# A change to a kernel

A Trainium2 kernel in raw Bass. Each change is traced through the code before it is run; then its result is given, and at the end why.

## The inputs

From the reference program:

~~~python
D_MODEL = 1024
BATCH = 1
SEQ = 256
DEPTH = 2
N_MIXERS = 2
N_A_LAYERS = (DEPTH + 1) // 2
N_B_LAYERS = DEPTH // 2
NORM_EPS = 1e-6
A_WIDTH = 2 * D_MODEL
A_GROUPS = 8
A_CHUNK = 128
A_GROUP_DIM = A_WIDTH // A_GROUPS
B_HEADS = 4
B_KEY_DIM = D_MODEL // 2
B_VAL_DIM = D_MODEL
B_HEAD_K = B_KEY_DIM // B_HEADS
B_HEAD_V = B_VAL_DIM // B_HEADS
B_GATE_RANK = 16
B_GATE_NORM = 16.0
B_CHUNK = 64
B_PROJ = 2 * B_KEY_DIM + 2 * B_VAL_DIM + B_GATE_RANK
P_HEADS = 8
P_NKEYS = 128
P_EXPERTS = P_NKEYS * P_NKEYS
P_QDIM = 256
P_HALF = P_QDIM // 2
P_TOPK = 16
P_BLOCK = 128
kernel_name = "hybrid_gmlp_gla_peer_trunk"
_drawn_inputs = setup_inputs
def setup_inputs(seed: int = 0) -> dict:
    key = jax.random.key(seed)
    ks = jax.random.split(key, 24)
    f32 = jnp.float32
    def nrm(k, shape, scale):
        return jax.random.normal(k, shape, f32) * scale
    return {
        "x": nrm(ks[0], (BATCH, SEQ, D_MODEL), 1.0),
        "norm_mix": 1.0 + nrm(ks[1], (DEPTH, D_MODEL), 0.02),
        "norm_ffn": 1.0 + nrm(ks[2], (DEPTH, D_MODEL), 0.02),
        "final_norm": 1.0 + nrm(ks[3], (D_MODEL,), 0.02),
        "a_w_in": nrm(ks[4], (N_A_LAYERS, D_MODEL, 2 * A_WIDTH), D_MODEL ** -0.5),
        "a_b_in": nrm(ks[5], (N_A_LAYERS, 2 * A_WIDTH), 0.02),
        "a_ln_g": 1.0 + nrm(ks[6], (N_A_LAYERS, A_WIDTH), 0.02),
        "a_ln_b": nrm(ks[7], (N_A_LAYERS, A_WIDTH), 0.02),
        "a_w_s": nrm(ks[8], (N_A_LAYERS, A_GROUPS, A_CHUNK, A_CHUNK), A_CHUNK ** -0.5),
        "a_b_s": 1.0 + nrm(ks[9], (N_A_LAYERS, A_GROUPS, A_CHUNK), 0.02),
        "a_w_out": nrm(ks[10], (N_A_LAYERS, A_WIDTH, D_MODEL), A_WIDTH ** -0.5),
        "b_w_in": nrm(ks[11], (N_B_LAYERS, D_MODEL, B_PROJ), D_MODEL ** -0.5),
        "b_w_g2": nrm(ks[12], (N_B_LAYERS, B_GATE_RANK, B_KEY_DIM), B_GATE_RANK ** -0.5),
        "b_b_g": nrm(ks[13], (N_B_LAYERS, B_KEY_DIM), 0.02),
        "b_norm": 1.0 + nrm(ks[14], (N_B_LAYERS, B_HEAD_V), 0.02),
        "b_w_out": nrm(ks[15], (N_B_LAYERS, B_VAL_DIM, D_MODEL), B_VAL_DIM ** -0.5),
        "p_w_q": nrm(ks[16], (DEPTH, D_MODEL, P_HEADS * P_QDIM), D_MODEL ** -0.5),
        "p_k1": nrm(ks[17], (DEPTH, P_NKEYS, P_HALF), P_HALF ** -0.5),
        "p_k2": nrm(ks[18], (DEPTH, P_NKEYS, P_HALF), P_HALF ** -0.5),
        "p_u": nrm(ks[19], (DEPTH, P_EXPERTS, D_MODEL), D_MODEL ** -0.5),
        "p_v": nrm(ks[20], (DEPTH, P_EXPERTS, D_MODEL), P_HEADS ** -0.5),
    }
def setup_inputs(seed=0):
    import zlib
    import numpy as np
    out = dict(_drawn_inputs(seed))
    spreads = {}
    factors = {'final_norm': 2.986, 'b_b_g': 6.669, 'b_norm': 3.887}
    for name, (base, spread) in spreads.items():
        noise = np.random.default_rng([zlib.crc32(name.encode()), seed]).standard_normal(out[name].shape)
        drawn = base * np.exp(spread * noise) if base else spread * noise
        out[name] = __import__('jax').numpy.asarray(drawn.astype(out[name].dtype))
    for name, factor in factors.items():
        out[name] = (out[name] * factor).astype(out[name].dtype)
    return out
~~~

## The kernel

This version passes the check below. Parts that the changes do not touch are left out, as marked.

~~~python
from contextlib import ExitStack
import numpy as np
import concourse.bass as bass
from concourse import mybir
F32 = mybir.dt.float32
F32R = mybir.dt.float32r
BF16 = mybir.dt.bfloat16
U32 = mybir.dt.uint32
U8 = mybir.dt.uint8
ALU = mybir.AluOpType
ACT = mybir.ActivationFunctionType
AX = mybir.AxisListType
P = 128
D = 1024
KB = D // P
T = 256
TT = T // P
TILE = 1024
BANK = 512
EPS = 1e-6
A_WIDTH = 2048
A_GROUPS = 8
A_GDIM = A_WIDTH // A_GROUPS
A_BLOCKS = 2 * A_WIDTH // TILE
YB = A_WIDTH // P
B_HEADS = 4
B_HK = 128
B_HV = 256
# ... lines 29 to 33 left out
NK = 128
TOPK = 16
# ... lines 36 to 63 left out
RAW_SLOTS = 4
# ... lines 65 to 67 left out
N_AIN = A_BLOCKS * KB
N_AOUT = YB
AOUT_PLACE = (18, 20, 8, 11, 12, 0, 1, 2, 3, 4, 5, 6, 7)
AOUT_ORDER = (2, 3, 4, 0, 1) + tuple(range(5, 16))
EARLY_PLACE = (22, 24, 19, 23, 26, 27, 28, 29, 18, 20, 21, 25)
# ... lines 73 to 78 stand in the diff
AIN = 0
AOUT = AIN + N_AIN
SPLIT_TILES = AOUT + N_AOUT
HEADS_AHEAD = 2
# ... lines 83 to 138 left out
def trunk(nc, t, out):
    with ExitStack() as ctx:
        def sb(name, shape, dt=F32, align=32):
            return ctx.enter_context(nc.sbuf_tensor(name, shape, dt, align_bytes=align))
        def sem(name):
            return ctx.enter_context(nc.semaphore(name))
        ident = sb("ident", [P, P], align=64)[:, :]
        consts = sb("consts", [P, P + TOPK], align=64)
        tri16, iota = consts[:, 0:P], consts[:, P:P + TOPK]
        keysT = sb("keysT", [P, 2, 2, NK])
# ... lines 149 to 152 left out
        (scores,) = overlay([("scores", [P, TT, P_ROWS, NK], F32)])
        tile_hi = [sb(f"tile_hi{s}", [P, TILE], F32R) for s in range(SPLIT_SLOTS)]
        tile_lo = [sb(f"tile_lo{s}", [P, TILE], F32R) for s in range(SPLIT_SLOTS)]
        (hT,) = overlay([("hT", [P, KB, T], F32)])
# ... lines 157 to 159 left out
        (qT, diag) = overlay([("qT", [P, Q_SLOTS, T], F32), ("diag", [P, DIAGS, P], F32)])
        hT_lo = sb("hT_lo", [P, KB, T], F32R)
        x = sb("x", [P, TT, D])
        hn = sb("hn", [P, TT, D])
        gain_row = sb("gain_row", [P, D])
        ids = sb("ids", [P, TT, P_HEADS, TOPK], U32)
        gate = sb("gate", [P, TT, P_HEADS, TOPK])
        dots = sb("dots", [P, 2, TOPK])
        acted = sb("acted", [P, 2, TOPK])
        topv = sb("topv", [P, TT, 2, TOPK])
        topi = sb("topi", [P, TT, 2, TOPK], U32)
        topi16 = sb("topi16", [P, TT, 2, TOPK], BF16)
# ... lines 172 to 179 stand in the diff
        gate_diag = sb("gate_diag", [P, 2 * BATCH, P])
        places = overlay([(f"row{s}", [P, 2 * D], F32) for s in range(ROW_SLOTS)])
        rows = [places[s] for s in SLOT_PLACE]
        def wide(place, name, shape, dt=F32):
# ... lines 184 to 194 left out
        square_rest = wide(9, "square_rest", [P, TILE])
# ... lines 196 to 225 left out
        held = [scores[:, 1, 0:P_HEADS, :].rearrange("p a b -> p (a b)"), last_wide, scores[:, 1, P_HEADS:P_ROWS, :].rearrange("p a b -> p (a b)")]
        held += held_late
        kept = [sb(f"kept{i}", [P, TILE]) for i in range(len(KEPT) - len(KEPT_PLACE))]
        aout += kept[:N_AOUT - len(AOUT_PLACE)]
        kept += [kept_late for kept_late in kept_wide]
        masks = sb("masks", [P, B_LEVELS + 1, P], U8)
        bnorm_row = sb("bnorm_row", [P, B_HV])
# ... lines 233 to 239 stand in the diff
        sumsq = sb("sumsq", [P, TT, 2])
        meansq = sb("meansq", [P, TT])
        rms = sb("rms", [P, TT])
        rstd = sb("rstd", [P, TT])
# ... lines 244 to 248 left out
        add_weight = sb("add_weight", [P, 2])
        half_ids = sb("half_ids", [P, 2, LAST], U32)
        twice = sb("twice", [P, 2, LAST])
# ... lines 252 to 261 stand in the diff
        x_turned, gain_cols_loaded, x_rms_ready = sem("x_turned"), sem("gain_cols_loaded"), sem("x_rms_ready")
        b_in_loaded = [sem(f"b_in_loaded{k}") for k in range(2)]
        ln_g_loaded = sem("ln_g_loaded")
# ... lines 265 to 269 left out
        x_ready = {i: sem(f"x_ready{i}") for i in range(1, 5)}
# ... lines 271 to 274 left out
        hn_ready = {i: sem(f"hn_ready{i}") for i in range(1, 5)}
        hn_turned = {i: sem(f"hn_turned{i}") for i in range(1, 4)}
        hT_ready, hT_copied = sem("hT_ready"), sem("hT_copied")
# ... lines 278 to 287 left out
        query_used = sem("query_used")
        q_copied = [sem(f"q_copied{l}") for l in range(2)]
        scores_done = [sem(f"scores_done{l}") for l in range(2)]
        scores_copied = [sem(f"scores_copied{l}") for l in range(2)]
# ... lines 292 to 305 left out
        def x_block(kb):
            return psum[:, 4 + kb // 2, kb % 2 * T:(kb % 2 + 1) * T]
        def query_tile(c):
# ... lines 309 to 316 stand in the diff
            return aout[n - AOUT], *aout_ready(n - AOUT)
        def row_turn(n):
            return 16 * (n // ROW_SLOTS + 1)
        block = ctx.enter_context(nc.Block())
        @block.sync
        def _(sp):
            sp.dma_start(ident, t["ident"]).then_inc(ident_loaded, 16)
# ... lines 324 to 327 left out
            def stage(name, first, start, end):
                count = first + start - RAW_SLOTS + 1
                with sp.Fori(start // RAW_SLOTS, end // RAW_SLOTS) as i:
                    for s in range(RAW_SLOTS):
                        sp.wait_ge(lo_ready, i * RAW_SLOTS + (count + s - start))
# ... lines 333 to 357 left out
            for i in KEPT_LATE:
# ... lines 359 to 363 left out
                else:
                    place = EARLY_PLACE.index(KEPT_PLACE[i - len(KEPT) + len(KEPT_PLACE)]) + RAW_SLOTS
                    sp.wait_ge(query_used, QUERIES.index((place, None)) + 1)
                sp.dma_start(kept[i][:, :], t[name][c]).then_inc(kept_loaded, 16)
            for m, (name, c, h) in enumerate(WEIGHTS):
                if m < RAW_SLOTS:
                    sp.wait_ge(query_used, QUERIES.index((m, 1)) + 1)
# ... lines 371 to 373 left out
                if m == PLACE["b_rv", N_BRV - 1, 0]:
                    sp.wait_ge(shifted, P_HEADS + 4)
                    sp.wait_ge(query_used, len(QUERIES))
# ... lines 377 to 385 left out
            for b in range(2 * TT):
                h, cols = b // 2, slice(b % 2 * BANK, b % 2 * BANK + BANK)
                sp.wait_ge(hn_ready[4], b + 1)
                sp.dma_start(out[h][:, cols], hn[:, h, cols]).then_inc(stored, 16)
# ... lines 390 to 462 left out
        def _(act):
            def hi_at(n):
                tile, loaded, count = split_tile(n)
                act.wait_ge(loaded, count)
# ... lines 467 to 470 left out
                act.activation(tile_hi[split_slot(n)][:, :], tile[:, :], ACT.Copy).then_inc(hi_ready, 1)
            def square(i, h, rest=None):
                for half in range(2):
                    cols = slice(half * BANK, (half + 1) * BANK)
                    act.wait_ge(x_ready[i], 2 * h + half + 1)
                    act.activation(hn[:, h, cols] if rest is None else rest[:, cols], x[:, h, cols], ACT.Square, scale=D ** -0.5,
                                   accum_out=sumsq[:, h, half:half + 1]).then_inc(squares[i], 1)
# ... lines 478 to 481 left out
            def turned(dst, ready, copied, first, bank):
                for half in range(2):
                    act.wait_ge(ready, first + half + 1)
                    act.activation(dst[:, 4 * half:4 * half + 4, :], psum[:, bank + half, :].rearrange("p (a b) -> p a b", a=4),
                                   ACT.Copy).then_inc(copied, 1)
            def spread_x(kb):
                act.wait_ge(x_turned, kb // 2 + 1)
                act.activation(hT_hi[:, kb, :], x_block(kb), ACT.Copy, scale=gain_cols[:, 0, kb:kb + 1]).then_inc(hT_hi_ready, 1)
            def square_x(h):
                act.activation(hn[:, h, :], x[:, h, :], ACT.Square, accum_out=sumsq[:, h, 0:1]).then_inc(squares[0], 1)
# ... lines 492 to 499 left out
            def a_gelu(j, h):
                act.wait_ge(ain_biased, 2 * TT * j + 2 * h + 2)
                if j < 2:
                    z = zv[:, h, j * TILE:(j + 1) * TILE]
                    act.activation(z, z, ACT.Gelu, accum_out=v_sum[:, h, j:j + 1]).then_inc(ain_gelu, 1)
                else:
                    z = zu[:, h, (j - 2) * TILE:(j - 1) * TILE]
                    act.activation(z, z, ACT.Gelu).then_inc(ain_gelu, 1)
            def copy_y(part, h):
                for c in (2 * part, 2 * part + 1):
                    act.wait_ge(y_turned, 4 * part + 2 * h + c % 2 + 1)
                    dst, ready = (yT_hi[part], yT_hi_ready) if h == 0 else (yT_other[part], yT_other_ready)
                    act.activation(dst[:, 4 * (c % 2):4 * (c % 2) + 4, :],
                                   psum[:, 4 * part + 2 * h + c % 2, :].rearrange("p (a b) -> p a b", a=4), ACT.Copy).then_inc(ready, 1)
# ... lines 514 to 532 left out
                    copy_y(0, n - AOUT + 1)
            a_gelu(3, 0)
            for n in range(AOUT + 2, SPLIT_TILES):
                hi_at(n)
# ... lines 537 to 551 stand in the diff
                    act.activation(qT[:, c % Q_SLOTS, :], psum[:, c % 2, 0:T], ACT.Copy).then_inc(q_copied[0], 1)
                else:
                    act.activation(qT[:, (c - 1) % Q_SLOTS:(c - 1) % Q_SLOTS + 2, h * P:(h + 1) * P],
# ... lines 555 to 560 stand in the diff
                        ins = act.activation(scores[:, half, c:c + 2, :].rearrange("p a b -> p (a b)"), psum[:, 2 + s % 2, half * T:(half + 1) * T],
                                             ACT.Copy, scale=rstd[:, 0:1] if half == 0 else 1.0)
                    ins.then_inc(scores_copied[0], 1)
                elif h == 0:
                    act.wait_ge(rstd_ready, 1)
                    act.activation(scores[:, 0, c:c + 2, :].rearrange("p a b -> p (a b)"), psum[:, s % 2, T:2 * T], ACT.Copy,
                                   scale=rstd[:, 0:1]).then_inc(scores_copied[0], 1)
                else:
                    act.activation(scores[:, 1, c:c + 2, :].rearrange("p a b -> p (a b)"), psum[:, s % 2, T:2 * T], ACT.Copy).then_inc(scores_copied[0], 1)
            def head_queries(h, g):
                j = query_number(h, g)
                for c in (2 * g, 2 * g + 1):
# ... lines 573 to 578 left out
                    if j >= 2:
                        act.wait_ge(scores_done[1], j - 1)
                    act.activation(qT[:, 2 * (j % 2) + c % 2, 0:P], psum[:, query_bank(j) + c % 2, 0:P], ACT.Copy).then_inc(q_copied[1], 1)
            def head_scores(h, g):
                j = query_number(h, g)
                act.wait_ge(scores_done[1], j + 1)
                if h == 1:
                    act.wait_ge(shifted, 2 * P_HEADS + g + 1)
                act.activation(scores[:, 0, 2 * g:2 * g + 2, :].rearrange("p a b -> p (a b)"), psum[:, score_bank(j), 0:T],
                               ACT.Copy).then_inc(scores_copied[1], 1)
# ... lines 589 to 594 left out
            def gelu(n, many):
                _, h, g, k = group_of(n)
                act.wait_ge(dotted, n + many)
                act.activation(acted[:, n // TOPK % 2, k:k + many], dots[:, n // TOPK % 2, k:k + many], ACT.Gelu).then_inc(gelu_done, 1)
                gelus[0] += 1
            def spread_gate(n):
# ... lines 601 to 605 left out
                act.activation(gate_diag[:, m % (2 * BATCH), :], ident, ACT.Copy, scale=gate[:, h, g, k:k + 1]).then_inc(gate_spread, 1)
            def weigh(n):
# ... lines 608 to 613 left out
                act.activation(diag[:, m % DIAGS, :], gate_diag[:, m % (2 * BATCH), :], ACT.Copy, scale=acted[:, n // TOPK % 2, k:k + 1]).then_inc(diag_ready, 1)
            def copy_gain(number, bank):
                for d in range(2):
                    act.wait_ge(gain_spread, 2 * number + d + 1)
                    act.activation(gain_row[:, d * BANK:(d + 1) * BANK], psum[:, bank + d, :], ACT.Copy, scale=16.0).then_inc(gain_copied, 1)
            def mix(h, w):
# ... lines 620 to 624 left out
                if w == TURNED:
                    act.wait_ge(gla_loaded, 16 * N_GLA)
                    for half in range(2):
                        act.wait_ge(hn_turned[2], 2 * h + half + 1)
# ... lines 629 to 632 left out
                if w == LOW_RANK + 2:
                    act.wait_ge(ones_made, 1)
                    act.wait_ge(glr_done, h + 1)
                    act.activation(g_lrT[0:B_RANK, :], psum[0:B_RANK, base, 0:P], ACT.Copy).then_inc(glr_copied, 1)
                c = (w - FIRST_QK - 2) // 2
                if (w - FIRST_QK) % 2 == 0 and 0 <= c < N_BQK:
                    act.wait_ge(weight_used, PLACE["b_qk", c, h] + 1)
                    src = psum[:, c % 4, c // 4 * P:(c // 4 + 1) * P]
                    if c < B_HEADS:
                        act.activation(gq[:, c, :], src, ACT.Copy, scale=float(B_HK) ** -0.5).then_inc(qk_copied, 1)
                    else:
                        act.activation(gk[:, c - B_HEADS, :], src, ACT.Copy).then_inc(qk_copied, 1)
# ... lines 645 to 647 left out
                if w == DECAY_Z + 1:
                    act.wait_ge(la_abs, h + 1)
                    act.activation(z_tmp, z_tmp, ACT.Exp, scale=-1.0).then_inc(la_exp, 1)
                    act.wait_ge(la_exp, h + 1)
                    act.activation(z_tmp, z_tmp, ACT.Ln, bias=1.0).then_inc(la_ln, 1)
                if w == CUMSUM + 2:
                    act.wait_ge(gcum_done, h + 1)
                    act.activation(gcum[:, :, :].rearrange("p a b -> p (a b)"), psum[:, base, :], ACT.Copy).then_inc(gcum_copied, 1)
# ... lines 656 to 664 left out
                if w == FIRST_RV + 2 * N_BRV:
                    act.wait_ge(weight_used, PLACE["b_rv", N_BRV - 1, h] + 1)
                    for half in range(2):
                        act.activation(bv[:, h, half * BANK:(half + 1) * BANK], psum[:, base + half, :], ACT.Copy).then_inc(bv_copied, 1)
                if w == SIGMOID:
                    act.wait_ge(weight_used, PLACE["b_rv", KB - 1, h] + 1)
                    act.wait_ge(level_done, level_number(h, B_LEVELS))
                    for half in range(2):
                        act.activation(bo[:, half * BANK:(half + 1) * BANK], psum[:, half, :], ACT.Sigmoid).then_inc(sig_done, 1)
# ... lines 674 to 689 left out
                if w == X_TURN + 2:
                    turned(hT_query, hn_turned[3], hT_query_ready, 2 * h, 2)
            def queries(at, place):
                for h, g, first in place:
                    if at == first + 3:
# ... lines 695 to 702 stand in the diff
            for n in range(BATCH):
                if not is_added(n):
                    spread_gate(n)
            for n in range(0, 2 * ROWS, BATCH):
# ... lines 707 to 743 left out
        def _(dve):
# ... lines 745 to 750 left out
            def did(ins):
                ins.then_inc(dve_chain, 1)
                chain[0] += 1
                return chain[0]
            def after(number):
                dve.wait_ge(dve_chain, number)
            def add_sums(i, h, first_bank, ended):
                for half in range(2):
                    dve.wait_ge(*ended[half])
                    part = x[:, h, half * BANK:(half + 1) * BANK]
                    dve.tensor_tensor(part, psum[:, first_bank + half, :], part, ALU.add).then_inc(x_ready[i], 1)
            def add_eps(i, h):
                dve.wait_ge(squares[i], 2 * h + 1)
                dve.tensor_scalar(meansq[:, h:h + 1], sumsq[:, h, 0:1], EPS, None, ALU.add).then_inc(eps_added[i], 1)
            def scale(i, h, load):
                dve.wait_ge(rms_ready[i], h + 1)
                after(did(dve.reciprocal(rstd[:, h:h + 1], rms[:, h:h + 1])))
                if load < len(gain_loaded) - 2:
                    dve.wait_ge(gain_loaded[load], 16)
                else:
                    dve.wait_ge(gain_copied, 2 * (load - len(gain_loaded) + 2) + 2)
                for half in range(2):
                    cols = slice(half * BANK, (half + 1) * BANK)
# ... lines 774 to 786 left out
            def a_bias(j, banks):
                dve.wait_ge(tile_used, (j + 1) * KB)
                dve.wait_ge(b_in_loaded[j // 2], 16)
                for b in banks:
                    h, cols = b // 2, (j % 2) * TILE + (b % 2) * BANK
                    z = zv if j < 2 else zu
                    after(x_scaled[0])
                    dve.scalar_tensor_tensor(z[:, h, cols:cols + BANK], psum[:, 4 * (j % 2) + b, :], x_rstd[:, h:h + 1],
                                             b_in[j // 2][:, cols:cols + BANK], ALU.mult, ALU.add).then_inc(ain_biased, 1)
            v_shifted, x_scaled = {}, []
            def shift_v(h, c):
                cols = slice(c * TILE, (c + 1) * TILE)
# ... lines 799 to 802 left out
            def scale_v(h, c):
                cols = slice(c * TILE, (c + 1) * TILE)
# ... lines 805 to 869 left out
            def top_first(lists, values, places):
                many = range(len(lists))
                n8 = [did(dve.max(values[r][:, 0:8], lists[r])) for r in many]
# ... lines 873 to 878 left out
            def top_second(lists, values, places):
                many = range(len(lists))
                n8 = [did(dve.max(values[r][:, 8:16], lists[r])) for r in many]
# ... lines 882 to 888 left out
            def choose_first(j):
                l, h, g, _ = group_of(j * TOPK)
                if l == 0:
                    dve.wait_ge(scores_copied[0], score_set(h, g) + 1)
                else:
                    dve.wait_ge(scores_copied[1], query_number(h, g) + 1)
# ... lines 895 to 917 left out
            def choose_fourth(j):
# ... lines 919 to 934 left out
                full = [P, 2, TOPK, TOPK]
# ... lines 936 to 942 left out
                if j == GROUPS - 1:
                    end = slice(TOPK - LAST, TOPK)
                    for part in range(2):
                        after(did(dve.tensor_scalar(twice[:, part, :], numbers[:, h, 1, end], 2.0, float(part), ALU.mult, ALU.add)))
                        did(dve.scalar_tensor_tensor(half_ids[:, part, :], numbers[:, h, 0, end], 2.0 * NK, twice[:, part, :], ALU.mult, ALU.add))
                new = slice(TOPK // 2 if j == 0 else 0, TOPK)
                dve.scalar_tensor_tensor(ids[:, h, g, new], numbers[:, h, 0, new], float(NK), numbers[:, h, 1, new],
                                         ALU.mult, ALU.add).then_inc(ids_ready, 1)
            def choose_early():
# ... lines 952 to 960 stand in the diff
                square = [P, half, half]
                sums = did(dve.tensor_tensor(cand[:, 0, 0:half * half].rearrange("p (a b) -> p a b", a=half),
                                             topv[:, 0, 0, 0:half].unsqueeze(2).broadcast_to(square),
                                             topv[:, 0, 1, 0:half].unsqueeze(1).broadcast_to(square), ALU.add))
                after(n8[1])
                did(dve.tensor_copy(topi16[:, 0, :, 0:half], topi[:, 0, :, 0:half]))
                after(sums)
                after(did(dve.max(candv[:, 0, 0:8], cand[:, 0, 0:half * half])))
# ... lines 969 to 979 stand in the diff
                dve.scalar_tensor_tensor(ids[:, 0, 0, 0:half], numbers[:, 0, 0, 0:half], float(NK), numbers[:, 0, 1, 0:half],
                                         ALU.mult, ALU.add).then_inc(first_ids_ready, 1)
            def choose_rest():
                lists, values, _ = score_lists(0)
                after(chain[0])
                for r in range(2):
                    did(dve.match_replace(lists[r], values[r][:, 0:8], lists[r], LOWEST))
# ... lines 987 to 989 left out
            def gates(j):
# ... lines 991 to 994 left out
                dve.tensor_scalar(gate[:, h, g, :], gate[:, h, g, :], head_inv[:, h:h + 1], None, ALU.mult).then_inc(gates_ready, 1)
            def dot(n):
# ... lines 997 to 1000 left out
                dve.scalar_tensor_tensor(u, u, 1.0, hn[:, h, :], ALU.mult, ALU.mult, accum_out=dots[:, n // TOPK % 2, k:k + 1]).then_inc(dotted, 1)
            def last_weight(n):
# ... lines 1003 to 1007 left out
                dve.tensor_tensor(add_weight[:, m % 2:m % 2 + 1], gate[:, h, g, k:k + 1], acted[:, n // TOPK % 2, k:k + 1], ALU.mult).then_inc(added_weight, 1)
            def add_last(n, width):
# ... lines 1010 to 1013 left out
                dve.scalar_tensor_tensor(x[:, 1, 0:width], rows[n % ROW_SLOTS][:, D:D + width], add_weight[:, m % 2:m % 2 + 1], x[:, 1, 0:width],
                                         ALU.mult, ALU.add).then_inc(row_added, 1)
            def add_row(n):
# ... lines 1017 to 1022 left out
                dve.tensor_tensor(add_weight[:, m % 2:m % 2 + 1], gate[:, h, g, k:k + 1], acted[:, n // TOPK % 2, k:k + 1], ALU.mult).then_inc(added_weight, 1)
# ... lines 1024 to 1026 left out
                dve.scalar_tensor_tensor(x[:, h, :], rows[n % ROW_SLOTS][:, D:2 * D], add_weight[:, m % 2:m % 2 + 1], x[:, h, :],
                                         ALU.mult, ALU.add).then_inc(row_added, 1)
# ... lines 1029 to 1044 left out
            def decayed(h, L):
                dve.wait_ge(decay_ready, (B_LEVELS + 1) * h + L)
                dve.wait_ge(qk_copied, 2 * B_HEADS * (h + 1))
                if L == 1:
                    if h == 0:
                        dve.tensor_tensor(k_last[:, :, :], gk[:, :, :], ed[1][:, :, :], ALU.mult).then_inc(qk_decayed, 1)
# ... lines 1051 to 1056 left out
                dve.tensor_tensor(ke[L % 2][:, :, :], gk[:, :, :], ed[L % 2][:, :, :], ALU.mult).then_inc(qk_decayed, 1)
# ... lines 1058 to 1069 left out
            def mix(h, w):
# ... lines 1071 to 1076 left out
                if w == SCALED:
                    dve.wait_ge(rms_ready[2], h + 1)
                    after(did(dve.reciprocal(rstd[:, h:h + 1], rms[:, h:h + 1])))
                    for half in range(2):
                        cols = slice(half * BANK, (half + 1) * BANK)
                        dve.tensor_scalar(hn[:, h, cols], x[:, h, cols], rstd[:, h:h + 1], None, ALU.mult).then_inc(hn_ready[2], 1)
# ... lines 1083 to 1096 left out
                if w == SILU:
                    dve.wait_ge(sig_done, 2 * h + 2)
                    dve.wait_ge(level_done, level_number(h, B_LEVELS + 1))
                    for half in range(2):
                        cols = slice(half * BANK, (half + 1) * BANK)
                        dve.tensor_tensor(br[:, cols], psum[:, half, :], bo[:, cols], ALU.mult).then_inc(br_gated, 1)
                    dve.wait_ge(br_gated, 2 * h + 2)
                    r3 = br[:, :].rearrange("p (g v) -> p g v", g=B_HEADS)
                    dve.tensor_tensor(r3, r3, bnorm_row[:, :].unsqueeze(1).broadcast_to([P, B_HEADS, B_HV]), ALU.mult).then_inc(silu_done, 1)
                if w == OUT + 5:
                    dve.wait_ge(o_squares, h + 1)
                    dve.tensor_scalar(head_ms[:, 1, :], head_ms[:, 0, :], 1.0 / B_HV, EPS, ALU.mult, ALU.add).then_inc(o_ms, 1)
                if w == O_SCALED:
# ... lines 1110 to 1112 left out
                    for d in range(B_HEADS):
                        cols = slice(d * B_HV, (d + 1) * B_HV)
                        dve.scalar_tensor_tensor(bo[:, cols], psum[:, d // 2, (d % 2) * B_HV:(d % 2 + 1) * B_HV],
                                                 head_ms[:, 3, d:d + 1], br[:, cols], ALU.mult, ALU.mult).then_inc(o_ready, 1)
# ... lines 1117 to 1120 left out
                if w == X_TURN:
                    scale(3, h, 1)
                if w == NEXT_CHOICE:
                    choose_first((2 + h) * P_HEADS)
                if w == NEXT_CHOICE + 1:
                    choose_second((2 + h) * P_HEADS)
                if w == NEXT_CHOICE + 2:
                    choose_third((2 + h) * P_HEADS)
# ... lines 1129 to 1151 stand in the diff
                dot(n)
                _, h, g, k = group_of(n)
                w = n % PICKS
                j = n // TOPK + 1
                if n == SUM_ADD:
                    add_sums(1, 1, 2, [(sums_done, 3), (sums_done, 4)])
                if n == SUM_EPS:
                    add_eps(1, 1)
                if n == SUM_SCALE:
# ... lines 1161 to 1167 stand in the diff
                    mix(n // PICKS - 1, w)
                if n >= 3 * PICKS:
                    if w == SUMS:
                        dve.wait_ge(row_added, added_rows(3 * PICKS))
                        add_sums(4, 0, 4, [(row_used, product_rows(3 * PICKS))] * 2)
                    if w == ROOT:
                        add_eps(4, 0)
# ... lines 1175 to 1199 left out
        def _(pe):
            def product(o, a, b, start=False, stop=False):
                return pe.matmul(o, a, b, start=start, stop=stop, skip_group_check=True)
            def moving_tile(slot, ready, rest_ready, first_bank, a_hi, a_lo, start, stop, a_lo_ready=None, bank_free=None):
                pe.wait_ge(hi_ready, ready)
                for a, first in ((a_hi, start), (a_lo, False)):
                    if a is a_lo and a_lo_ready is not None:
                        pe.wait_ge(*a_lo_ready)
                    for h in range(TT):
                        cols = slice(h * P, (h + 1) * P)
# ... lines 1210 to 1214 left out
                for h in range(TT):
                    cols = slice(h * P, (h + 1) * P)
# ... lines 1217 to 1219 left out
            def half_tile(n, a_hi, a_lo, start):
                w_hi, w_lo = tile_hi[split_slot(n)], tile_lo[split_slot(n)]
                pe.wait_ge(hi_ready, n + 1)
                for a, first in ((a_hi, start), (a_lo, False)):
                    for d in range(2):
                        product(psum[:, d, :], a, w_hi[:, d * BANK:(d + 1) * BANK], start=first)
                pe.wait_ge(lo_ready, n + 1)
                for d in range(2):
                    ins = product(psum[:, d, :], a_hi, w_lo[:, d * BANK:(d + 1) * BANK])
                ins.then_inc(tile_used, 1)
# ... lines 1230 to 1235 stand in the diff
                        product(psum[:, d, :], a_hi, w_hi[:, cols])
                        product(psum[:, d, :], a_lo, w_hi[:, cols])
                        pe.wait_ge(lo_ready, n + i + 1)
                        ins = product(psum[:, d, :], a_hi, w_lo[:, cols], stop=i == 1)
                    ins.then_inc(sums_done, 1)
            def other_tile(c, columns=(0, 1)):
                pe.wait_ge(*aout_ready(c))
                pe.wait_ge(yT_other_ready, 2 if c < KB else 4)
                for d in columns:
                    ins = product(psum[:, 2 + d, :], yT_other[c // KB][:, c % KB, :], aout[c][:, d * BANK:(d + 1) * BANK], start=c == 0, stop=c == YB - 1)
                    if c == YB - 1:
                        ins.then_inc(sums_done, 1)
                if 1 in columns and c < YB - 1:
                    ins.then_inc(other_used, 1)
            def turn(src, first_bank, blocks):
                for b in range(blocks):
                    ins = pe.transpose(psum[:, first_bank + b // 4, (b % 4) * P:(b % 4 + 1) * P], src[:, b * P:(b + 1) * P], ident)
                return ins
            def turn_half(i, h, bank):
                for half in range(2):
# ... lines 1256 to 1263 stand in the diff
                    if kb == 0:
                        pe.wait_ge(x_loaded[h], 16)
                    ins = pe.transpose(x_block(kb)[:, h * P:(h + 1) * P], x[:, h, kb * P:(kb + 1) * P], ident)
# ... lines 1267 to 1277 left out
            def turn_y(part, h):
                for c in (2 * part, 2 * part + 1):
                    pe.wait_ge(y_ready, 8 * part + 4 * h + 4)
                    turn(zu[:, h, c * BANK:(c + 1) * BANK], 4 * part + 2 * h + c % 2, 4).then_inc(y_turned, 1)
# ... lines 1282 to 1304 left out
            last_half_tiles(AOUT + YB - 2, [(yT_hi1[:, kb, :], yT_lo1[:, kb, :]) for kb in (KB - 2, KB - 1)])
            def query(i):
                c, h = QUERIES[i]
                w, loaded, count = query_tile(c)
                s = i // 2
                pe.wait_ge(loaded, count)
                if h != 0:
# ... lines 1312 to 1317 stand in the diff
                    pe.wait_ge(q_copied[0], s + 2 * ALONE - 1)
                elif s >= 2:
# ... lines 1320 to 1329 stand in the diff
                if s in (ALONE + 2, ALONE + 3):
                    pe.wait_ge(scores_copied[0], s - 1)
                for part in range(2):
                    for half in range(TT) if h is None else (h,):
                        o = psum[:, 2 + s % 2, half * T + part * NK:half * T + (part + 1) * NK] if h is None else psum[:, s % 2, T + part * NK:T + (part + 1) * NK]
                        ins = product(o, qT[:, (c + part) % Q_SLOTS, half * P:(half + 1) * P], keysT[:, 0, part, :], start=True, stop=True)
                ins.then_inc(scores_done[0], 1)
            def weight(name, c, h):
                if (name, c) in HELD:
                    i = HELD.index((name, c))
                    pe.wait_ge(held_loaded[HELD_LOADS[i]], 16 * HELD_LOADS.count(HELD_LOADS[i]))
# ... lines 1341 to 1348 left out
            def columns(name, c, h, src, o, first=None):
# ... lines 1350 to 1352 left out
                ins.then_inc(weight_used if first is None else first, 1)
# ... lines 1354 to 1359 left out
            def head_query(h, g, part):
                j = query_number(h, g)
                pe.wait_ge(hT_query_ready, 2 * h + 2)
                pe.wait_ge(q_copied[1], 2 * j)
                if j == 6:
                    pe.wait_ge(bv_copied, 4)
                if j == 8:
                    pe.wait_ge(scores_copied[1], 8)
# ... lines 1368 to 1372 left out
            def head_scores(h, g):
                j = query_number(h, g)
                pe.wait_ge(q_copied[1], 2 * j + 2)
                if j >= 2:
                    pe.wait_ge(scores_copied[1], j - 1)
# ... lines 1378 to 1380 left out
                ins.then_inc(scores_done[1], 1)
# ... lines 1382 to 1393 left out
            def mix(h, w):
# ... lines 1395 to 1404 left out
                if (w - FIRST_QK) % 2 == 0 and 0 <= c < N_BQK:
                    if c == 0 and h == 0:
                        pe.wait_ge(scores_copied[0], len(QUERIES) // 2)
                    if c == 0 and h == 1:
                        pe.wait_ge(q_copied[1], 2 * HEADS_EARLY)
                    if c == 2 and h == 1:
                        pe.wait_ge(scores_copied[1], HEADS_EARLY)
# ... lines 1412 to 1414 left out
                if w == LOW_LOG:
                    pe.wait_ge(glr_copied, h + 1)
                    pe.wait_ge(ones_made, 1)
                    product(psum[:, base + 1, :], g_lrT[:, :], w_g2, start=True, stop=True).then_inc(la_done, 1)
# ... lines 1419 to 1446 left out
                if w == O_TURN:
                    for half in range(2):
                        pe.wait_ge(o_ready, B_HEADS * h + 2 * half + 2)
                        turn(bo[:, half * BANK:(half + 1) * BANK], 2 + half, KB // 2).then_inc(o_turned, 1)
                kb = (w - FIRST_BOUT) // 2
                if (w - FIRST_BOUT) % 2 == 0 and 0 <= kb < N_BOUT:
                    pe.wait_ge(oT_ready, 2 * h + 2)
                    if h == 1:
                        pe.wait_ge(scores_copied[1], P_HEADS - 1)
# ... lines 1456 to 1458 left out
            def spread_gain(number, bank):
                pe.wait_ge(gain_loaded[len(gain_loaded) - 2 + number], 16)
                for d in range(2):
                    product(psum[:, bank + d, :], tri16[0:1, :], gain_row[0:1, d * BANK:(d + 1) * BANK], start=True, stop=True).then_inc(gain_spread, 1)
            def queries(at, place):
                for h, g, first in place:
                    if at in (first, first + 1):
# ... lines 1466 to 1480 stand in the diff
            turn_y(1, 1)
            for c in range(7, len(AOUT_PLACE)):
                other_tile(c)
            query(2)
            query(3)
            for n in range(2 * ROWS):
                l, h, _, _ = group_of(n)
                w = n % PICKS
                if not is_added(n):
                    m = product_rows(n)
                    pe.wait_ge(diag_ready, m + 1)
                    if l == 1 and w == 0:
                        pe.wait_ge(x_ready[3], 2 * h + 2)
# ... lines 1494 to 1521 left out
def _layout(i):
    a = {k: np.asarray(v) for k, v in i.items()}
    def moving(w, blocks):
        kb = w.shape[0] // P
# ... lines 1526 to 1533 left out
    r = {
# ... lines 1535 to 1540 left out
        "w_sT": a["a_w_s"][0].transpose(2, 0, 1),
        "b_sT": a["a_b_s"][0].T,
        "gains": np.stack([a[k][l] for l in range(2) for k in ("norm_mix", "norm_ffn")] + [a["final_norm"]]),
        "keysT": np.stack([np.stack([a[k][l].T for k in ("p_k1", "p_k2")], axis=1) for l in range(2)], axis=1),
# ... lines 1545 to 1551 stand in the diff
        "ident": np.eye(P, dtype=np.float32),
        "consts": np.concatenate([(s <= tk) / 16.0, np.broadcast_to(np.arange(TOPK), (P, TOPK))], axis=1).astype(np.float32),
        "masks": np.stack(masks, axis=1).astype(np.uint8),
    }
# ... lines 1556 to 1569 left out
~~~

## The check

Each version is built for the chip and then run in the instruction-level simulator with its race detector on. The run must end, and the outputs must be finite and agree with the reference within bounds. A version can fail by a data race, a semaphore race, a deadlock, NaN or inf, wrong values, a read of memory that it has not written, or a refusal by the build. The simulator fills memory that was never written with NaN and refuses most reads of bytes that still belong to an earlier tile.

## Change 1, to the kernel above

~~~diff
--- before.py
+++ after.py
@@ -73,6 +73,7 @@
 SLOT_PLACE = (7, 8, 4, 5, 6, 0, 1, 2, 3)
 SLOT_TILES = (0, 0, 3, 4, 5, 7, 9, 11, 13)
 N_WQ = P_ROWS
+AOUT_ALONE = 4
 N_BQK = 2 * B_KEY // P
 N_BRV = 2 * KB
 N_BOUT = KB
@@ -172,8 +173,8 @@
         cand = sb("cand", [P, TT, CANDS])
         candv = sb("candv", [P, TT, TOPK])
         candpos = sb("candpos", [P, TT, TOPK], U32)
-        part1 = sb("part1", [P, TT, TOPK], U32)
-        part2 = sb("part2", [P, TT, TOPK], U32)
+        parts = sb("parts", [P, 2, TT, TOPK], U32)
+        part1, part2 = parts[:, 0, :, :], parts[:, 1, :, :]
         pos = sb("pos", [P, TT, 2, TOPK], BF16)
         look = sb("look", [P, 2, TOPK, TOPK], BF16)
         numbers = sb("numbers", [P, TT, 2, TOPK])
@@ -233,7 +234,7 @@
         w_g2 = qT[0:G_ROWS, :, P:T]
         w_g = sb("w_g", [P, KB, B_RANK])
         g_lrT = sb("g_lrT", [G_ROWS, P])
-        gain_cols = sb("gain_cols", [P, 2, KB])
+        gain_cols = sb("gain_cols", [P, 3, KB])
         x_rstd = sb("x_rstd", [P, TT])
         head_ms = sb("head_ms", [P, 4, B_HEADS])
         b_sT = sb("b_sT", [P, A_GROUPS])
@@ -252,10 +253,10 @@
         psum = ctx.enter_context(nc.psum_tensor("psum", [P, 8, BANK], F32))
         raw_loaded = [sem(f"raw_loaded{s}") for s in range(RAW_SLOTS)]
         hi_ready, lo_ready, tile_used = sem("hi_ready"), sem("lo_ready"), sem("tile_used")
-        aout_loaded = [sem(f"aout_loaded{c}") for c in range(KB)] + [sem(f"aout_pair_loaded{c}") for c in range(KB // 2)]
+        aout_loaded = [sem(f"aout_loaded{c}") for c in range(AOUT_ALONE)] + [sem(f"aout_pair_loaded{c}") for c in range((YB - AOUT_ALONE) // 2)]
         other_used = sem("other_used")
         gain_spread, gain_copied = sem("gain_spread"), sem("gain_copied")
-        gain_applied, rstd_ready, first_ids_ready = sem("gain_applied"), sem("rstd_ready"), sem("first_ids_ready")
+        hT_shared, first_score, first_copied, rstd_ready, first_ids_ready = sem("hT_shared"), sem("first_score"), sem("first_copied"), sem("rstd_ready"), sem("first_ids_ready")
         ident_loaded, consts_loaded = sem("ident_loaded"), sem("consts_loaded")
         x_loaded = [sem(f"x_loaded{h}") for h in range(TT)]
         gain_loaded = [sem(f"gain_loaded{i}") for i in range(3)]
@@ -309,8 +310,10 @@
             if RAW_SLOTS <= c < RAW_SLOTS + EARLY_Q:
                 return early_q[c - RAW_SLOTS], early_loaded, 16 * EARLY_Q
             return raw[c], raw_loaded[c], 16 * (N_AIN // RAW_SLOTS + 1)
+        def first_block(kb):
+            return psum[:, (4, 5, 2, 3)[kb // 2], kb % 2 * P:(kb % 2 + 1) * P]
         def aout_ready(c):
-            return (aout_loaded[c], 16) if c < KB else (aout_loaded[KB + (c - KB) // 2], 32)
+            return (aout_loaded[c], 16) if c < AOUT_ALONE else (aout_loaded[AOUT_ALONE + (c - AOUT_ALONE) // 2], 32)
         def split_tile(n):
             if n < AOUT:
                 return raw[n % RAW_SLOTS], raw_loaded[n % RAW_SLOTS], loads(n)
@@ -537,15 +540,21 @@
                 if n == AOUT + 5:
                     copy_y(1, 0)
             act.preload_act_table(ACT.Sqrt)
-            square(1, 0, square_rest)
-            turned(hT[:, :, 0:P], hn_turned[1], hT_copied, 0, 4)
+            for half in range(2):
+                act.wait_ge(hn_turned[1], 2 * half + 1)
+                for kb in (4 * half, 4 * half + 1):
+                    act.activation(hT[:, kb, 0:P], first_block(kb), ACT.Copy, scale=gain_cols[:, 2, kb:kb + 1]).then_inc(hT_copied, 1)
+                if half == 0:
+                    square(1, 0, square_rest)
             root(1, 0)
-            a_gelu(3, 1)
             def copy_query(i):
                 c, h = QUERIES[i]
-                if h is not None and c % 2 == 0:
+                if h is not None and c % 2 == 0 and i > 0:
                     return
                 act.wait_ge(query_used, i + 1)
+                if i < 2:
+                    act.activation(qT[:, i, 0:P], psum[:, i, 0:P], ACT.Copy).then_inc(q_copied[0], 1)
+                    return
                 if i >= Q_SLOTS:
                     act.wait_ge(scores_done[0], i // 2 - 1)
                 if h is None:
@@ -555,6 +564,13 @@
                                    psum[:, i // 2 % 2, 0:T].rearrange("p (a b) -> p a b", a=2), ACT.Copy).then_inc(q_copied[0], 2)
             def copy_scores(s):
                 c, h = QUERIES[2 * s]
+                if s == 0:
+                    act.wait_ge(rstd_ready, 1)
+                    act.wait_ge(first_score, 1)
+                    act.activation(scores[:, 0, 0, :], psum[:, 0, T:T + NK], ACT.Copy, scale=rstd[:, 0:1]).then_inc(first_copied, 1)
+                    act.wait_ge(scores_done[0], 1)
+                    act.activation(scores[:, 0, 1, :], psum[:, 1, T:T + NK], ACT.Copy, scale=rstd[:, 0:1]).then_inc(scores_copied[0], 1)
+                    return
                 act.wait_ge(scores_done[0], s + 1)
                 if h is None:
                     for half in range(TT):
@@ -695,8 +711,10 @@
                         head_queries(h, g)
                     if at == first + 6:
                         head_scores(h, g)
+            copy_query(0)
             copy_query(1)
             copy_scores(0)
+            a_gelu(3, 1)
             act.preload_act_table(ACT.Exp)
             exp(0)
             copy_y(1, 1)
@@ -952,9 +970,11 @@
                 lists, values, places = score_lists(0)
                 many = range(2)
                 half = TOPK // 2
-                dve.wait_ge(scores_copied[0], 1)
                 after(chain[0])
-                n8 = [did(dve.max(values[r][:, 0:8], lists[r])) for r in many]
+                n8 = []
+                for r in many:
+                    dve.wait_ge(*((first_copied, 1), (scores_copied[0], 1))[r])
+                    n8.append(did(dve.max(values[r][:, 0:8], lists[r])))
                 for r in many:
                     after(n8[r])
                     n8[r] = did(dve.max_index(places[r][:, 0:8], values[r][:, 0:8], lists[r]))
@@ -969,11 +989,9 @@
                 after(did(dve.max_index(candpos[:, 0, 0:8], candv[:, 0, 0:8], cand[:, 0, 0:half * half])))
                 did(dve.tensor_scalar(part1[:, 0, 0:half], candpos[:, 0, 0:half], 3, None, ALU.logical_shift_right))
                 after(did(dve.tensor_scalar(part2[:, 0, 0:half], candpos[:, 0, 0:half], half - 1, None, ALU.bitwise_and)))
-                did(dve.tensor_copy(pos[:, 0, 0, 0:half], part1[:, 0, 0:half]))
-                after(did(dve.tensor_copy(pos[:, 0, 1, 0:half], part2[:, 0, 0:half])))
                 full = [P, 2, half, half]
                 some = look[:, 0:2, 0:half, 0:half]
-                after(did(dve.tensor_tensor(some, pos[:, 0, :, 0:half].unsqueeze(3).broadcast_to(full),
+                after(did(dve.tensor_tensor(some, parts[:, :, 0, 0:half].unsqueeze(3).broadcast_to(full),
                                             iota[:, 0:half].unsqueeze(1).unsqueeze(1).broadcast_to(full), ALU.is_equal)))
                 after(did(dve.tensor_tensor(some, some, topi16[:, 0, :, 0:half].unsqueeze(2).broadcast_to(full), ALU.mult)))
                 after(did(dve.tensor_reduce(numbers[:, 0, :, 0:half], some, AX.X, ALU.add)))
@@ -1129,23 +1147,25 @@
                 if w == NEXT_CHOICE + 3:
                     choose_fourth((2 + h) * P_HEADS)
             dve.memset(g_lrT[:, :], 1.0).then_inc(ones_made, 1)
-            dve.wait_ge(gain_loaded[0], 16)
             for half in range(2):
                 cols = slice(half * BANK, (half + 1) * BANK)
                 dve.wait_ge(sums_done, half + 1)
                 dve.tensor_tensor(x[:, 0, cols], psum[:, half, :], x[:, 0, cols], ALU.add).then_inc(x_ready[1], 1)
-                dve.wait_ge(x_ready[1], half + 1)
-                dve.tensor_tensor(hn[:, 0, cols], x[:, 0, cols], gain_row[:, cols], ALU.mult).then_inc(gain_applied, 1)
-            add_eps(1, 0)
-            a_bias(A_BLOCKS - 1, (2, 3))
+                if half == 1:
+                    add_eps(1, 0)
+                dve.wait_ge(hn_turned[1], 2 * half + 2)
+                for kb in (4 * half + 2, 4 * half + 3):
+                    dve.tensor_scalar(hT[:, kb, 0:P], first_block(kb), gain_cols[:, 2, kb:kb + 1], None, ALU.mult).then_inc(hT_shared, 1)
             dve.wait_ge(rms_ready[1], 1)
             dve.reciprocal(rstd[:, 0:1], rms[:, 0:1]).then_inc(rstd_ready, 1)
-            dve.wait_ge(rstd_ready, 1)
-            dve.wait_ge(gain_applied, 2)
-            dve.wait_ge(hn_turned[1], 2)
-            dve.tensor_scalar(hn[:, 0, :], hn[:, 0, :], rstd[:, 0:1], None, ALU.mult).then_inc(hn_ready[1], 2)
+            a_bias(A_BLOCKS - 1, (2, 3))
             choose_early()
             gate_u(1, 1)
+            dve.wait_ge(rstd_ready, 1)
+            dve.wait_ge(gain_loaded[0], 16)
+            for half in range(2):
+                cols = slice(half * BANK, (half + 1) * BANK)
+                dve.scalar_tensor_tensor(hn[:, 0, cols], x[:, 0, cols], rstd[:, 0:1], gain_row[:, cols], ALU.mult, ALU.mult).then_inc(hn_ready[1], 1)
             choose_rest()
             gates(0)
             for n in range(2 * ROWS):
@@ -1161,7 +1181,7 @@
                     scale(1, 1, 0)
                 if n == SUM_COPY:
                     for half in range(2):
-                        dve.wait_ge(hn_turned[1], 3 + half)
+                        dve.wait_ge(hn_turned[1], 5 + half)
                         dve.tensor_copy(hT[:, 4 * half:4 * half + 4, P:T],
                                         psum[:, 6 + half, :].rearrange("p (a b) -> p a b", a=4)).then_inc(hT_ready, 1)
                 if PICKS <= n < 3 * PICKS:
@@ -1230,6 +1250,8 @@
             def last_half_tiles(n, operands):
                 for d in range(2):
                     for i, (a_hi, a_lo) in enumerate(operands):
+                        if d == 1 and i == 1:
+                            turn_first(0)
                         w_hi, w_lo = tile_hi[split_slot(n + i)], tile_lo[split_slot(n + i)]
                         cols = slice(d * BANK, (d + 1) * BANK)
                         pe.wait_ge(hi_ready, n + i + 1)
@@ -1256,8 +1278,11 @@
                     pe.wait_ge(hn_ready[i], 2 * h + half + 1)
                     turn(hn[:, h, half * BANK:(half + 1) * BANK], bank + half, KB // 2).then_inc(hn_turned[i], 1)
             def turn_first(half):
-                pe.wait_ge(gain_applied, half + 1)
-                turn(hn[:, 0, half * BANK:(half + 1) * BANK], 4 + half, KB // 2).then_inc(hn_turned[1], 1)
+                pe.wait_ge(x_ready[1], half + 1)
+                for kb in range(4 * half, 4 * half + 4):
+                    ins = pe.transpose(first_block(kb), x[:, 0, kb * P:(kb + 1) * P], ident)
+                    if kb % 2 == 1:
+                        ins.then_inc(hn_turned[1], 1)
             pe.wait_ge(ident_loaded, 16)
             for kb in range(KB):
                 for h in range(TT):
@@ -1312,6 +1337,8 @@
                     pe.wait_ge(hT_ready, 2)
                 if h is None and s == ALONE:
                     pe.wait_ge(scores_copied[0], i - 2 * ALONE + ALONE - 1)
+                elif s == 1:
+                    pe.wait_ge(scores_copied[0], 1)
                 elif h is None:
                     pe.wait_ge(q_copied[0], i - 1)
                 elif s in (2 * ALONE, 2 * ALONE + 1):
@@ -1320,10 +1347,21 @@
                     pe.wait_ge(scores_copied[0], s - 1)
                 o = psum[:, c % 2, 0:T] if h is None else psum[:, s % 2, c % 2 * P:(c % 2 + 1) * P]
                 for kb in range(KB):
-                    if i == 0 and kb % 4 == 0:
-                        pe.wait_ge(hT_copied, kb // 4 + 1)
                     ins = product(o, w[:, kb * P:(kb + 1) * P], hT[:, kb, :] if h is None else hT[:, kb, h * P:(h + 1) * P], start=kb == 0, stop=kb == KB - 1)
                 ins.then_inc(query_used, 1)
+            def first_query(c, half):
+                w, loaded, count = query_tile(c)
+                pe.wait_ge(loaded, count)
+                pe.wait_ge(hT_copied, 2 * half + 2)
+                pe.wait_ge(hT_shared, 2 * half + 2)
+                for kb in range(4 * half, 4 * half + 4):
+                    ins = product(psum[:, c, 0:P], w[:, kb * P:(kb + 1) * P], hT[:, kb, 0:P], start=kb == 0, stop=kb == KB - 1)
+                if half == 1:
+                    ins.then_inc(query_used, 1)
+            def first_scores(part):
+                pe.wait_ge(q_copied[0], part + 1)
+                product(psum[:, part, T:T + NK], qT[:, part, 0:P], keysT[:, 0, part, :], start=True, stop=True).then_inc(
+                    first_score if part == 0 else scores_done[0], 1)
             def query_scores(s):
                 c, h = QUERIES[2 * s]
                 pe.wait_ge(q_copied[0], 2 * s + 2)
@@ -1466,15 +1504,15 @@
                         head_query(h, g, at - first)
                     if at == first + 4:
                         head_scores(h, g)
-            other_tile(0, (0,))
-            turn_first(0)
-            other_tile(0, (1,))
+            first_query(0, 0)
             turn_first(1)
-            query(0)
-            query(1)
-            other_tile(1, (0,))
-            query_scores(0)
-            other_tile(1, (1,))
+            first_query(1, 0)
+            first_query(0, 1)
+            first_query(1, 1)
+            first_scores(0)
+            first_scores(1)
+            other_tile(0)
+            other_tile(1)
             mix_v(1, 1)
             for c in range(2, 7):
                 other_tile(c)
@@ -1545,7 +1583,7 @@
         "b_qk": stationary(b_w[:, :2 * B_KEY]),
         "b_rv": moving(np.concatenate([b_w[:, 2 * B_KEY + D:2 * B_KEY + 2 * D], b_w[:, 2 * B_KEY:2 * B_KEY + D]], axis=1), 2),
         "w_g": b_w[:, 2 * B_KEY + 2 * D:].reshape(KB, P, B_RANK).transpose(1, 0, 2),
-        "gain_cols": a["norm_mix"].reshape(2, KB, P).transpose(2, 0, 1),
+        "gain_cols": np.concatenate([a["norm_mix"], a["norm_ffn"][0:1]]).reshape(3, KB, P).transpose(2, 0, 1),
         "w_g2": np.concatenate([a["b_w_g2"][0], np.zeros((G_ROWS - 1 - B_RANK, B_KEY), np.float32), a["b_b_g"]]).reshape(G_ROWS, Q_SLOTS, P),
         "b_norm": a["b_norm"][0],
         "b_out": moving(a["b_w_out"][0], 1),
~~~

### Trace

1. The diff, in order.
- `AOUT_ALONE = 4`: `aout_loaded` becomes 4 single and 6 pair semaphores (was 8 and 4); `aout_ready` follows.
- `parts` [P,2,TT,TOPK] U32 replaces `part1`/`part2`; these become views.
- `gain_cols` grows to 3 rows (32 more bytes); the host adds `norm_ffn[0]`.
- `gain_applied` goes; `hT_shared`, `first_score`, `first_copied` come.
- `first_block`: banks 4,5,2,3, 256 columns each.
- ACT: scaled `hT` copies, `a_gelu(3, 1)` moved later, `copy_query(0)`/`(1)` one block each, `copy_scores(0)` split.
- DVE: `choose_early` waits per list and compares `parts` directly; half of `hT` is written by DVE; `hn[:, 0]` is computed late; `SUM_COPY` waits 5 and 6.
- PE: `turn_first(0)` inside `last_half_tiles`; `turn_first` transposes `x`; `first_query`, `first_scores`; a wait for s == 1; `other_tile(0)` and `(1)` later.

2. Semaphore total: 8+4 becomes 4+6 (minus 2), and one name becomes three (plus 2). Net 0. Pair indices: c=4,5 give 4, and c=14,15 give 4+5=9, the last of 10. A wait for 32 needs both loads, so no partial count meets it. Could tile 4 now wait for a tile 5 whose place is freed only later? `AOUT_ORDER` loads 4, 0, 1, 5. The waits before tile 5's load are left out; tile 5 is the next split tile anyway. The printed lines show no cycle.

3. `parts[:, 0, :, :]` is [P,TT,TOPK], so `part1[:, 0, 0:half]` keeps its meaning. The compare reads `parts[:, :, 0, 0:half]` as [P,2,8] broadcast to [P,2,8,8], with one partition dim and three free dims, as `pos` had. Input U32 is converted to fp32 on the Vector engine and values 0..7 are exact. `after(did(... part2 ...))` waits on the newest chain number, which covers part1 on the FIFO engine. Legal and ordered.

4. Can `turn_first(0)` deadlock at d=1, i=1? It waits `x_ready[1]` 1. DVE needs `sums_done` 1, incremented at d=0, i=1, already issued. DVE's add needs nothing from the last product. The transposes then raise `hn_turned[1]` to 1 (bank 4) and 2 (bank 5). They do not touch bank 1, so its open group keeps its has_written bits; the Trainium skill limits a clear to the bank written. Banks 4 and 5 last held `turn_y(1, 0)`. Those were copied into `yT_hi[1]`, which the d=0 products already needed. Closes.

5. Counts by hand.
- ACT: wait 1, read bank 4 (kb 0,1), `hT_copied` 2. Then squares wait `x_ready` 1 and 2. The second needs the last product and DVE's second add.
- DVE: wait 2, read bank 5 (kb 2,3), `hT_shared` 2. Then `sums_done` 2, add, `x_ready` 2. `add_eps` waits `squares[1]` 1, which ACT's first square gives.
- PE: `first_query(0, 0)` waits 2 and 2. `turn_first(1)` waits `x_ready` 2, writes banks 2 and 3, and raises `hn_turned` to 3 and 4.
- ACT waits 3 (bank 2), DVE waits 4 (bank 3); both counts reach 4.
- PE: `first_query(1, 0)`, then `(0, 1)` and `(1, 1)` at 4 and 4.
No engine waits on itself or on a later instruction, and ACT and DVE read different banks.

6. Bank reuse. `first_query(0, 0)` starts on bank 0; DVE's read of it ended before `x_ready` 1, awaited by `turn_first(0)`. Bank 1 is started by `first_query(1, 0)`, after `turn_first(1)` waited for `x_ready` 2. This is why that order matters. Banks 2,3 held `y` for `yT_other[0]`: ACT's `copy_y(0, 1)` precedes its later `hi_at` calls, and PE has waited for the last `hi_ready`. ACT is FIFO, so those reads are over. `other_tile(0)` restarts banks 2,3 after PE waited for `hT_copied` and `hT_shared` 4.

7. Does the early `hT` write hit an operand still being read? After `turn_first(0)` only the last product with `yT_hi1`/`yT_lo1` block 7 and the last tiles is open, while `hT[:, 0:4, 0:P]` is written. The overlay lines are left out. If a `yT` tile lay flat over either 4 KiB half of `hT`, its block 7 would start at byte 3584 or 7680 of `hT`. Those are columns P:T of kb 3 or 7, which are not written here. No overlap can be shown from the printed lines.

8. Query values. `hT` is x times `norm_ffn[0]`, unscaled; scores are scaled by `rstd` at the copy, as before. `gain_cols` bytes: DVE passes `sums_done`, behind products that needed ACT's gained `hT_hi`, so the load precedes. The load's own wait is left out but unchanged. `qT` slots 0 and 1 are what `(c - 1) % Q_SLOTS` gave. `copy_query(0)` passes the guard because of `i > 0`; `q_copied[0]` totals 2, so s=1 still reaches 4.

9. Scores. Part 0 goes to bank 0 columns 256..383 after `q_copied` 1; part 1 to bank 1 after `q_copied` 2. ACT reads bank 0 after `first_score` 1, bank 1 after `scores_done` 1. `rstd_ready` 1 comes from DVE before `choose_early`, so there is no cycle. `choose_early` waits `first_copied` for list 0 and `scores_copied` for list 1.

10. `query(2)`, s=1, writes bank 1, where part 1's scores were. The new branch waits `scores_copied[0]` 1. Could s=1 be a joint query with h None? The ALONE branch waits ALONE-1 then ALONE, which protects banks 0 and 1 only for even ALONE, so s=1 is single. s=2 on bank 0 waits `scores_copied` 1, also enough.

11. Late `hn[:, 0]`: DVE reads `x[:, 0]` it wrote itself. `hn_turned[1]` 4 was awaited, behind PE's `x_ready` 2, so the read-after-write is ordered. `rstd_ready` and `gain_loaded[0]` are awaited. `hn_ready[1]` gains 1+1=2, as before. `turn_half` for h=1 then lifts `hn_turned[1]` from 4 to 6, matching 5 and 6.

12. Removed order: `a_gelu(3, 1)` came before the query copies, so `mix_v(1, 1)` on PE was transitively behind `a_bias(3, (2, 3))`, which reads banks 6 and 7. Now `q_copied` 2 no longer implies it. Does `mix_v(1, 1)` write banks 6,7 without its own wait? Its body is left out. `mix_v` for part 0 has the same relation to the j=2 biases, so an explicit wait is likely. This stays open but unshown.

13. The ACT move cannot deadlock. `a_gelu(3, 1)` needs `a_bias`, which DVE issues before `choose_early`; `gate_u(1, 1)` follows, and PE's `other_tile(0)` and `(1)` need only loads and `yT_other_ready` 2.

14. Weighing: nothing printed fails. The riskiest new access is the bank 1 start by `first_query(1, 0)`, closed by `pe.wait_ge(x_ready[1], half + 1)` in `turn_first(1)`. Residual risks are the unseen `mix_v` wait, the overlay of `hT`, and unseen waits on changed counts, all towards a data race. A pass is the forecast.

Verdict before the run: it passes the check (chance of passing: 77 in 100).

### Result

The version passed the check. It also gave the right result on a Trainium2 chip.

## Why change 1 passed

A near version failed with a data race:

~~~text
PsumBankConflict: PSUM bank conflict (core 0): DVE READ(psum) and the earlier PE WRITE(psum) both use PSUM bank 6, partitions 0-31, and nothing orders them: the earlier instruction is PE instruction #710 and engine DVE is only synchronized with PE instructions through #704.
Prior Instruction I-11789 :  PE Matmult out=[dt.float32@psum_set+3456:[[4096, 128], [1, 128]]] in=[dt.float32@ident_set:[[128, 128], [1, 128]], dt.float32@hn_set+1408:[[2048, 128], [1, 128]]] start_tensor_calc=True stop_tensor_calc=True is_transpose=True tile_size=(128, 128) tile_position=(0, 0)  update:S[hn_turned1]++1
[cut]
~~~

From that version to this one:

~~~diff
--- before.py
+++ after.py
@@ -1182,5 +1182,5 @@
                 if n == SUM_COPY:
                     for half in range(2):
-                        dve.wait_ge(hn_turned[1], 3 + half)
+                        dve.wait_ge(hn_turned[1], 5 + half)
                         dve.tensor_copy(hT[:, 4 * half:4 * half + 4, P:T],
                                         psum[:, 6 + half, :].rearrange("p (a b) -> p a b", a=4)).then_inc(hT_ready, 1)
~~~

The easiest place to break was a count. `turn_first` used to raise `hn_turned[1]` once per half, 2 in all, so `turn_half` for h=1 brought it to 3 and 4. Now `if kb % 2 == 1: ins.then_inc(hn_turned[1], 1)` raises it twice per half, 4 in all, and the h=1 turns bring it to 5 and 6. `SUM_COPY` must therefore use `dve.wait_ge(hn_turned[1], 5 + half)`.

The near version kept `3 + half`. Values 3 and 4 are already reached by `turn_first(1)` in banks 2 and 3, and DVE has already awaited 4, so nothing held its copies from banks 6 and 7. The message names PE #710, a transpose into `psum_set+3456` = 6·512 + 384, the fourth block of bank 6. Its source is `hn_set+1408` = 1024 + 384, h=1, and it updates `hn_turned1`. DVE was synchronized only through #704.

The rule comes from code and message together: a wait threshold must count every earlier increment of its semaphore. The PSUM skill page adds that TensorE writing and VectorE reading one bank and quadrant at once is a collision. A chip run of the near version: not run.

The trace in hindsight. The forecast was right. Step 11 decided it: 4 from the h=0 turns, "then lifts `hn_turned[1]` from 4 to 6, matching 5 and 6", which is the line the near version lacked. Step 5's counts 1 to 4 over banks 4, 5, 2, 3 recount correctly. Step 14 ranked bank 1 as the riskiest access; its closing line holds too. Step 7 supposed a flat overlay, step 10 inferred the parity of `ALONE`, and step 12 rested on the left-out body of `mix_v`; the simulator pass shows no race there in the checked program. The chip's right result adds only that its output was right.

To carry over. When a change makes a producer increment a reused counting semaphore more often, recount every later absolute wait on it, including waits in code that otherwise stays the same.
